# A change to a kernel

A Trainium2 kernel in raw Bass. Each change is traced through the code before it is run; then its result is given, and at the end why.

## The inputs

From the reference program:

~~~python
D_MODEL = 1024
BATCH = 1
SEQ = 256
DEPTH = 1
GRID_W = 64
CTX_LEN = 256
HEAD_DIM = 64
GLA_WIDTH = D_MODEL // 4
RWKV_WIDTH = D_MODEL // 4
SSD_WIDTH = D_MODEL - GLA_WIDTH - RWKV_WIDTH
GLA_HEADS = GLA_WIDTH // HEAD_DIM
GLA_DV = HEAD_DIM
GLA_DK = HEAD_DIM // 2
GLA_KEY_WIDTH = GLA_HEADS * GLA_DK
GLA_GATE_RANK = 16
GLA_GATE_TAU = 16.0
GLA_CHUNK = 16
RWKV_HEADS = RWKV_WIDTH // HEAD_DIM
RWKV_N = HEAD_DIM
RWKV_DECAY_RANK = 32
RWKV_A_RANK = 32
RWKV_GATE_RANK = 64
RWKV_DECAY_SCALE = 0.606531
RWKV_LN_EPS = 64e-5
SSD_HEADS = SSD_WIDTH // HEAD_DIM
SSD_P = HEAD_DIM
SSD_N = 128
SSD_GROUPS = 2
SSD_CONV = 4
SSD_CHUNK = 64
N_EXPERTS = 32
TOP_K = 4
D_FF = D_MODEL
SWIGLU_LIMIT = 7.0
SWIGLU_ALPHA = 1.702
NORM_EPS = 1e-6
GLA_COLS = 2 * GLA_KEY_WIDTH + 2 * GLA_WIDTH + 2 * GLA_GATE_RANK
RWKV_COLS = 3 * RWKV_WIDTH + 2 * RWKV_DECAY_RANK + RWKV_A_RANK + RWKV_GATE_RANK
SSD_XBC = SSD_WIDTH + 2 * SSD_GROUPS * SSD_N
IN_COLS = GLA_COLS + RWKV_COLS + SSD_COLS
~~~

The reference program's inputs, by name, type and shape:

~~~text
x: float32 [1, 256, 1024]
c: float32 [1, 1024]
ctx: float32 [1, 256, 1024]
c_ctx: float32 [1024]
w_ada: float32 [1, 1024, 6144]
b_ada: float32 [1, 6144]
norm1_g: float32 [1, 1024]
norm2_g: float32 [1, 1024]
w_in: float32 [1, 1024, 3280]
gla_gate_w: float32 [1, 2, 16, 128]
gla_gate_b: float32 [1, 2, 128]
gla_norm_g: float32 [1, 4, 64]
rw_mu: float32 [1, 2, 928]
rw_w0: float32 [1, 2, 256]
rw_w2: float32 [1, 2, 32, 256]
rw_a0: float32 [1, 256]
rw_a2: float32 [1, 32, 256]
rw_g2: float32 [1, 64, 256]
rw_kk: float32 [1, 256]
rw_ka: float32 [1, 256]
rw_rk: float32 [1, 4, 64]
rw_lnx_g: float32 [1, 4, 64]
rw_lnx_b: float32 [1, 4, 64]
ssd_conv_w: float32 [1, 4, 1024]
ssd_conv_b: float32 [1, 1024]
ssd_dt_bias: float32 [1, 2, 8]
ssd_a_log: float32 [1, 2, 8]
ssd_d: float32 [1, 8]
ssd_norm_g: float32 [1, 512]
w_out: float32 [1, 1024, 1024]
router_w: float32 [1, 1024, 32]
router_b: float32 [1, 32]
moe_w_gu: float32 [1, 32, 1024, 2048]
moe_b_gu: float32 [1, 32, 2048]
moe_w_down: float32 [1, 32, 1024, 1024]
moe_b_down: float32 [1, 32, 1024]
final_norm_g: float32 [1024]
~~~

## The kernel

This version passes the check below. Parts that the changes do not touch are left out, as marked.

~~~python
from contextlib import ExitStack
import concourse.bass as bass
import numpy as np
from concourse import mybir
from concourse.alu_op_type import AluOpType as ALU
F32 = mybir.dt.float32
I32 = mybir.dt.int32
ACT = mybir.ActivationFunctionType
P = 128
D, L, NT = 1024, 256, 512
KD = D // P
GRID_W = 64
# ... lines 13 to 15 left out
WORDS = 53152
# ... lines 17 to 22 left out
GLA0, RW0, SSD0, DT0 = 0, 800, 1728, 3264
(C_ID, C_TI, C_ONE, C_TIB, C_TX, C_TXB, C_BTI, C_BTX, C_BTIB, C_BTXB, C_HEAD) = range(11)
# ... lines 25 to 31 left out
def constants():
    u, t = np.arange(P)[:, None], np.arange(P)[None, :]
    same = u // 64 == t // 64
    blocks = [u == t, u <= t, u >= 0 * t, u >= t, u < t, u > t, (u <= t) & same, (u < t) & same,
              (u >= t) & same, (u > t) & same, same]
    for b in NC_LEVELS:
        blocks.append((u // (2 * b) == t // (2 * b)) & (u // b % 2 != t // b % 2))
    blocks.append(2.0 * (u == t))
    v = np.arange(2 * P)[None, :]
    wide = (u // 32 == v // 64)
    last = np.zeros((P, P))
    last[:, :64] = np.arange(64)
    last[:, 64] = np.arange(P) % E
    last[:, 65] = (np.arange(P) // E + 1) * SLOTS
    last[:, 66] = last[:, 65]
    last[:, 80:96] = u % 32 == np.arange(16)[None, :]
    last[:, 96:128] = u % 32 == np.arange(32)[None, :]
    small = np.zeros((P, 3 * P))
    r, q = u % 64, np.arange(64)[None, :]
    for i, m in enumerate((r < q, r > q, r <= q, r >= q, r == q)):
        small[:, 64 * i:64 * i + 64] = m
    return np.ascontiguousarray(np.concatenate([np.broadcast_to(b, (P, P)) for b in blocks] + [wide, last, small], 1),
                                dtype=np.float32)
class Rounds:
    def __init__(self, table, full, free):
        self.full, self.free, self.at = full, free, {}
# ... lines 58 to 65 left out
    def claim(self, pe, name):
        g, _, before, _ = self.at[name]
        if before > 0:
            pe.wait_ge(self.free[g], before)
    def filled(self, name, ins):
        ins.then_inc(self.full[self.at[name][0]], 1)
    def arrived(self, eng, name):
        g, value, _, _ = self.at[name]
        eng.wait_ge(self.full[g], value)
    def drained(self, name, ins):
        ins.then_inc(self.free[self.at[name][0]], 1)
    def partly(self, eng, name, parts):
        g, _, before, _ = self.at[name]
        eng.wait_ge(self.free[g], before + parts)
    def emptied(self, eng, name):
        g, _, _, after = self.at[name]
        eng.wait_ge(self.free[g], after)
# ... lines 83 to 98 left out
W_GROUPS = [(SSD0 + 1024, 512, ("B", "C")), (SSD0 + 512, 512, ("xs0", "xs1")), (SSD0, 512, ("z0", "z1")),
            (0, 512, ("gq", "gv")), (512, 288, ("og", "lg")), (RW0, 512, ("rr", "rk")), (RW0 + 512, 416, ("rv", "low"))]
ADA_AFTER = (1, 1, 1, 1, 2, 1, 1, 0, 2, 1, 2, 1, 1, 1)
RECIP_AT = 3
# ... lines 103 to 109 stand in the diff
        t += [("gz", 0, 1)] if n == "rk" else []
        t.append((n, (i + 1) % 3, 1))
    for i in (1, 2):
        t += [(f"ada{i}", 3, 1), (f"mt{i}", 3, 1)]
# ... lines 114 to 187 left out
def hybrid_block(nc, a):
    with ExitStack() as ctx:
        sem = lambda name: ctx.enter_context(nc.semaphore(name))
        arena = ctx.enter_context(nc.sbuf_tensor("arena", [P, WORDS], F32))
        ints = ctx.enter_context(nc.sbuf_tensor("ints", [P, 2 * EXTRA + 8], I32))
        PS = ctx.enter_context(nc.psum_tensor("PS", [P, 8, 512], F32))
        class Area:
            def __init__(self, start, end):
                self.at, self.end = start, end
            def take(self, *shape):
                n = int(np.prod(shape))
                ap = arena[:, self.at:self.at + n]
                self.at += n
                assert self.at <= self.end, (self.at, self.end, shape)
                if len(shape) == 2:
                    ap = ap.rearrange("p (a b) -> p a b", a=shape[0])
                if len(shape) == 3:
                    ap = ap.rearrange("p (a b c) -> p a b c", a=shape[0], b=shape[1])
                if len(shape) == 4:
                    ap = ap.rearrange("p (a b c d) -> p a b c d", a=shape[0], b=shape[1], c=shape[2])
# ... lines 208 to 226 stand in the diff
            slots[s] = keep.take(2048)
        big0 = keep.at - 4096
        u_area = Area(keep.at, WORDS)
# ... lines 230 to 235 left out
        xtok, hT = None, None
        tail = Area(WORDS - 8192, WORDS)
        xtok, hT = tail.take(4, D), tail.take(KD, NT)
# ... lines 239 to 245 stand in the diff
        dtk = sb_.take(4, 16)
        adt, wct, cumc = sb_.take(4, 16), sb_.take(2, 16), sb_.take(4, 16)
# ... lines 248 to 328 left out
        bdn = arena[:, glu_at:glu_at + D]
        ring_start = [slots[q] for q in (0, 6, 8, 10, 2, 4)] + [xT.rearrange("p k t -> p (k t)"), h2T.rearrange("p k t -> p (k t)")]
        ring = [arena[:, ap.offset:ap.offset + 4096] for ap in ring_start]
        full = [sem(f"pair_full{g}") for g in range(4)]
        free = [sem(f"pair_free{g}") for g in range(4)]
        R = Rounds(round_table(), full, free)
# ... lines 335 to 349 stand in the diff
        conv_init, conv_silu = named("conv_init conv_silu")
        dt_abs, dt_exp, dt_ready, ctx_w, xw_ready = named("dt_abs dt_exp dt_ready ctx_w xw_ready")
# ... lines 352 to 360 left out
        sel_ready, selw_ready, gathered, hg_ready, glu_ready, sig_ready, act_ready = named(
            "sel_ready selw_ready gathered hg_ready glu_ready sig_ready act_ready")
# ... lines 363 to 369 stand in the diff
        def o_of(h):
            return h % 2 * 2 + h // 2
# ... lines 372 to 376 left out
        def small_mask(i, *shape):
            m = C[:, C_SMALL:C_SMALL + 3, :].rearrange("p a b -> p (a b)")[:, 64 * i:64 * i + 64]
            for _ in shape:
                m = m.unsqueeze(1)
            return m.to_broadcast([P, *shape, 64])
# ... lines 382 to 388 left out
            return Nv[d][:, d, :, :] if i == 1 else Sh[d][:, i - 2, :, :]
        def chunk_of(i, d):
# ... lines 391 to 397 stand in the diff
        for i, (name, _) in enumerate(PROJ):
            used += [("in", g) for g, (_, _, names) in enumerate(W_GROUPS) if names[-1] == name]
            used += [("ada", n_ada + j) for j in range(ADA_AFTER[i])]
            n_ada += ADA_AFTER[i]
        loads += [streamed(kind, n) for kind, n in (("in", 0), ("in", 1), ("ada", 8), ("ada", 9))]
        loads += [streamed(kind, n + 2) for kind, n in used if n + 2 < (len(W_GROUPS) if kind == "in" else 24)]
        loads += [(2 + n, 1, "out", n) for n in range(4)]
        base = [0] * 14
        holder = [None] * 14
        place, before = {}, {}
        for s, width, kind, n in loads:
            before[kind, n] = sorted({h for h in holder[s:s + width] if h})
            base[s] += 1
# ... lines 411 to 424 stand in the diff
            q = PER * i + s
            return q % RING, m * 3 + q // RING
        def extra_at(j, s):
            return s, j + E * PER // RING
        block = ctx.enter_context(nc.Block())
        @block.sync
        def _(sp):
# ... lines 432 to 481 stand in the diff
            sp.dma_start(bdn[0:E, 0:D], a["moe_b_down"][0]).then_inc(late_in, 16)
            def load_slot(r, e, s):
                src = gu_k[bass.ds(e, 1), s, :, :] if s < 4 else dn_k[bass.ds(e, 1), s - 4, :, :]
                sp.dma_start(ring[r], src.rearrange("a p c -> p (a c)")).then_inc(ring_full[r], 16)
            for q in range(PER * GROUP):
                r, used = q % RING, q // RING
                if used:
                    sp.wait_ge(ring_free[r], used)
                elif r in (4, 5):
                    for x in range(2):
                        sp.wait_ge(slot_free[2 * r - 6 + x], base[2 * r - 6 + x])
                elif r == 6:
                    R.emptied(sp, "n2")
                    sp.wait_ge(h2_ready, 1)
                    R.emptied(sp, "xk0")
                    R.emptied(sp, "xk1")
                elif r == 7:
                    R.arrived(sp, "m5")
                    R.arrived(sp, "fg")
                    R.emptied(sp, "hk0")
                    R.emptied(sp, "hk1")
                load_slot(r, q // PER, q % PER)
            with sp.Fori(1, E // GROUP) as m:
                for i in range(GROUP):
                    for s in range(PER):
                        r, used = ring_at(m, i, s)
                        sp.wait_ge(ring_free[r], used)
                        load_slot(r, m * GROUP + i, s)
            R.emptied(sp, "lst")
            extra = sp.value_load(ints[0:1, 0:1], min_val=0, max_val=EXTRA)
            with sp.If(extra > 0):
                with sp.Fori(0, extra) as j:
                    e = sp.value_load(ints[0:1, bass.ds(j + 8, 1)], min_val=0, max_val=E - 1)
                    for s in range(PER):
                        r, used = extra_at(j, s)
                        sp.wait_ge(ring_free[r], used)
                        load_slot(r, e, s)
            for i in range(2):
                sp.wait_ge(out_ready, i + 1)
                sp.dma_start(a["out"][0, i * P:(i + 1) * P, :], xk[:, i, :]).then_inc(out_done, 16)
# ... lines 522 to 531 stand in the diff
                ins.then_inc(pool_step, 1)
                steps[0] += 1
# ... lines 534 to 536 left out
            for i, b in enumerate((P,) + NC_LEVELS):
# ... lines 538 to 600 left out
            pool.memset(ibase, 0.0).then_inc(zeroed, 1)
        @block.scalar
        def _(act):
            steps = [0]
            def step(ins):
                ins.then_inc(act_step, 1)
                steps[0] += 1
# ... lines 608 to 647 stand in the diff
            act.wait_ge(squares1, 4)
            for i in range(4):
# ... lines 650 to 657 left out
            R.drained("dtp", act.copy(dt_quarters, pair("dtp", 512)))
            conv = {"B": (BT, 4, NT), "C": (CT, 6, L), "xs0": (xsT[:, 0:2, :], 0, NT), "xs1": (xsT[:, 2:4, :], 2, NT)}
            def conv_start(name):
                dst, tile, n = conv[name]
                R.arrived(act, name)
                for j in range(2):
                    act.activation(dst[:, j, :], pair(name)[:, 512 * j:512 * j + n], ACT.Identity,
                                   bias=pc[:, 88 + 60 + tile + j:88 + 61 + tile + j],
                                   scale=pc[:, 88 + 28 + 16 + tile + j:88 + 29 + 16 + tile + j]).then_inc(conv_init, 1)
            def conv_end(name):
                dst, _, n = conv[name]
                R.emptied(act, name)
                act.activation(dst, dst, ACT.Silu).then_inc(conv_silu, 1)
# ... lines 671 to 675 left out
            conv_start("xs1")
            conv_end("xs0")
# ... lines 678 to 684 stand in the diff
            for q in range(2):
# ... lines 686 to 690 left out
            step(act.copy(KQ[:, 0, :], pair("gq")[:, 512 + L:1024]))
            R.drained("gq", act.copy(gkc, pair("gq")[:, 512:512 + L]))
            R.arrived(act, "gv")
            R.drained("gv", act.copy(gvT.rearrange("p a b -> p (a b)"), pair("gv")))
# ... lines 695 to 702 left out
            R.drained("xst0", act.copy(xtk[:, 0:2, :].rearrange("p a b -> p (a b)"), pair("xst0")))
            R.arrived(act, "xst1")
            R.drained("xst1", act.copy(xtk[:, 2:4, :].rearrange("p a b -> p (a b)"), pair("xst1")))
# ... lines 706 to 708 left out
            R.drained("gk", act.copy(gkt.rearrange("p a b -> p (a b)"), pair("gk", 256)))
            R.arrived(act, "gvt")
            R.drained("gvt", act.copy(gvk.rearrange("p a b -> p (a b)"), pair("gvt")))
            R.arrived(act, "gc")
            R.drained("gc", act.copy(gcum.rearrange("p a b -> p (a b)"), pair("gc", 512)))
# ... lines 714 to 716 left out
            R.drained("Bt", act.copy(Btok[:, :, :].rearrange("p a b -> p (a b)"), pair("Bt", 512)))
# ... lines 718 to 721 left out
            for h in range(8):
# ... lines 723 to 742 left out
                if h == 7:
                    R.arrived(act, "rg")
                    R.drained("rg", act.copy(rgt.rearrange("p a b -> p (a b)"), pair("rg", 512)))
# ... lines 746 to 755 left out
            R.drained("rvt", act.copy(Vt.rearrange("p a b -> p (a b)"), pair("rvt")))
# ... lines 757 to 768 left out
            def tokens_out(s):
                for d in range(2):
                    name = f"bk{s}{d}"
                    Q.arrived(act, name)
                    Q.drained(name, act.copy(bt[d][:, s % 2].rearrange("p x k -> p (x k)"), bank(name)))
                for d in range(2):
                    name = f"at{s}{d}"
                    Q.arrived(act, name)
                    Q.drained(name, act.copy(Z[d][:, s % 2, :, 1, :].rearrange("t (p c) k -> t c p k", p=2),
                                             bank(name, 256).rearrange("t (c p k) -> t c p k", c=2, p=2)))
            def values_out(s):
                for d in range(2):
                    name = f"bv{s}{d}"
                    Q.arrived(act, name)
                    Q.drained(name, act.copy(Z[d][:, s % 2, :, 0, :], bank(name, 256).rearrange("t (o v) -> t o v", o=4)))
            def solved_out(s):
                for d in range(2):
                    name = f"qg{s}{d}"
                    Q.arrived(act, name)
                    Q.drained(name, act.copy(QG[d].rearrange("t o x k -> t (o x k)"), bank(name)))
            def updates_out(s):
                for d in range(2):
# ... lines 791 to 794 left out
                    Q.drained(name, act.copy(Nv[d], banks(name, 128)))
# ... lines 796 to 826 left out
            R.drained("m5", act.copy(m5r, pair("m5")))
            R.arrived(act, "fg")
            R.drained("fg", act.copy(fgr, pair("fg")))
# ... lines 830 to 832 left out
            R.drained("xk0", act.copy(xk[:, 0, :], pair("xk0")))
            R.arrived(act, "xk1")
            R.drained("xk1", act.copy(xk[:, 1, :], pair("xk1")))
# ... lines 836 to 844 left out
            R.drained("hk0", act.copy(by_parity(h2k[:, 0, :]), in_pairs(pair("hk0"))))
            R.arrived(act, "hk1")
            R.drained("hk1", act.copy(by_parity(h2k[:, 1, :]), in_pairs(pair("hk1"))))
            act.wait_ge(rt_max, 1)
            act.activation(rt1, rt1, ACT.Exp).then_inc(rt_exp, 1)
            def copy_gathered(half, count, buffer, bank):
                act.wait_ge(gathered, count)
                act.copy(hg[:, buffer, 4 * half:4 * half + 4, :].rearrange("p k t -> p (k t)"), PS[:, bank, :]).then_inc(hg_ready, 1)
# ... lines 853 to 855 left out
            def copy_actT(n, half, src):
                act.wait_ge(actT_done, n * 2 + (half + 1))
                act.copy(actT[:, 2 * half:2 * half + 2].rearrange("p a b c -> p (a b c)"), src).then_inc(actT_ready, 1)
            def copy_selT(n, buffer):
                act.wait_ge(selT_done, n + 1)
                act.copy(SW[:, buffer, :], PS[:, 3, 0:L]).then_inc(sw_ready, 1)
            def expert(m, i, gathers):
# ... lines 863 to 872 left out
                act.copy(ye, PS[:, 3, :]).then_inc(ye_ready, 1)
            def extra_expert(j):
                n = j + E
                act.wait_ge(gathered, j + (E + 1))
                act.copy(hg[:, 0, 0:4, :].rearrange("p k t -> p (k t)"), PS[:, 2, :]).then_inc(hg_ready, 1)
# ... lines 878 to 884 left out
                act.copy(ye, PS[:, 3, :]).then_inc(ye_ready, 1)
# ... lines 886 to 904 left out
        def level_out(dve, i, step, settle):
            for part, h0 in (("a", 0), ("b", 2)):
# ... lines 907 to 910 left out
                src = level_blocks(i, part)
                if i == 1:
                    ins = dve.tensor_copy(blocks[:, :, 1:3, :], src)
                else:
                    mask = Cb(C_LEVEL + i - 2).bitcast(I32).unsqueeze(1).unsqueeze(1).to_broadcast([P, 2, 2, P])
                    ins = dve.copy_predicated(blocks[:, :, 0:4:3, :], mask, src)
                R.drained(f"l{i}{part}", ins)
        @block.vector
        def _(dve):
            steps = [0]
            def step(ins):
                ins.then_inc(vec_step, 1)
                steps[0] += 1
            def settle():
                dve.wait_ge(vec_step, steps[0])
# ... lines 926 to 936 stand in the diff
            dve.tensor_scalar(small[:, 4:8], small[:, 0:4], 1.0 / D, EPS, ALU.mult, ALU.add).then_inc(var1, 1)
            dve.wait_ge(root_ready, 1)
            run(dve.reciprocal(small[:, 12:16], small[:, 8:12]))
            dve.wait_ge(ident_in, 16)
            for i in range(4):
                dve.tensor_scalar(diagR[:, i, :], Cb(C_ID), small[:, 12 + i:13 + i], None, ALU.mult).then_inc(diag_ready, 1)
            def modulation(i):
                R.arrived(dve, f"ada{i}")
                if i:
                    R.arrived(dve, f"mt{i - 1}")
                R.drained(f"ada{i}", dve.tensor_copy(modrow, pair(f"ada{i}", 512)))
                R.arrived(dve, f"mt{i}")
                R.drained(f"mt{i}", dve.tensor_tensor(
                    mod[:, 16 * i:16 * i + 16, :].rearrange("p (j c) s -> p j c s", j=4),
                    pair(f"mt{i}", 512).rearrange("p (c j r) -> p j c r", c=4, j=4)[:, :, :, 0:2],
                    pc[:, 16 * i:16 * i + 16].rearrange("p (j c) -> p j c", j=4).unsqueeze(3).to_broadcast([P, 4, 4, 2]), ALU.add))
                R.emptied(dve, f"mt{i}")
            modulation(0)
            dve.scalar_tensor_tensor(out=A1, in0=mod[:, 8:16, :], scalar=1.0,
                                     in1=pc[:, 64:72].unsqueeze(2).to_broadcast([P, 8, 2]),
                                     op0=ALU.add, op1=ALU.mult).then_inc(mod_ready, 1)
            dve.wait_ge(mod_ready, 1)
            for i in range(4):
# ... lines 960 to 963 left out
                ins = dve.tensor_scalar(hT[:, k, L:NT], pair(f"h{i}")[:, 512 + L:1024], A1[:, k, 0:1], mod[:, k, 0:1],
# ... lines 965 to 971 stand in the diff
            for b in range(2):
                step(dve.tensor_copy(dcol[64 * b:64 * b + 64, :], dall[64 * b:64 * b + 64, b:8:2]))
# ... lines 974 to 976 left out
            def add_neighbours(dst, src, n, taps, name, last):
                work = []
                for off, wgt in taps:
                    for d_, s_ in zip(rows_of(dst, n), rows_of(src, n)):
                        w = d_.shape[2]
                        lo, hi = max(0, -off), w - max(0, off)
                        work.append((d_[:, :, lo:hi], s_[:, :, lo + off:hi + off], wgt))
                for i, (d_, s_, wgt) in enumerate(work):
# ... lines 985 to 990 left out
            for i, name in enumerate(("B", "C", "xs0", "xs1")):
                dst, tile, n = conv[name]
# ... lines 993 to 1021 left out
            for i, name in enumerate(("rr", "rk", "rv", "low")):
                R.arrived(dve, name)
                for j, (dst, m, n) in enumerate(shifted[name]):
                    c = 2 * i + j
                    src = pair(name)[0:m, 512 * j:512 * j + n]
# ... lines 1027 to 1092 left out
            def gather_heads(q):
                R.arrived(dve, f"yp{q}")
                R.drained(f"yp{q}", dve.scalar_tensor_tensor(out=cat[:, 4 + q, :], in0=xsT[:, q, L:NT], scalar=dcol[:, q:q + 1],
# ... lines 1096 to 1263 left out
            def outputs_out(s):
                for d in range(2):
# ... lines 1266 to 1271 left out
                    dst = oT[:, :, cols].rearrange("p c (q t) -> p q c t", q=2)
# ... lines 1273 to 1312 left out
            flat = lambda ap: ap.rearrange("p a b -> p (a b)")
            R.drained("rm", dve.scalar_tensor_tensor(out=flat(oT), in0=pair("rm", 512), scalar=-1.0 / 64, in1=flat(oT), op0=ALU.mult, op1=ALU.add))
            R.emptied(dve, "rm")
            dve.tensor_tensor(osq, flat(oT), flat(oT), ALU.mult).then_inc(squares_ready, 1)
# ... lines 1317 to 1320 left out
            run(dve.tensor_tensor(flat(oT), flat(oT), bon_tmp, ALU.mult))
# ... lines 1322 to 1328 left out
            for j in range(8):
                step(dve.tensor_scalar(dg[:, j, :], Cb(C_ID), mod[:, 40 + j, 0:1], None, ALU.mult))
                ins = dve.tensor_scalar(dg[:, 8 + j, :], Cb(C_ID), pc[:, 80 + j:81 + j], None, ALU.mult)
                if j < 7:
                    step(ins)
# ... lines 1334 to 1339 stand in the diff
                                                   in1=xT[:, k, :], op0=ALU.mult, op1=ALU.add)
                    if j < 3:
# ... lines 1342 to 1346 left out
            dve.tensor_tensor(sq2, flat(xT), flat(xT), ALU.mult).then_inc(squares_ready, 1)
            R.arrived(dve, "n2")
            R.drained("n2", dve.tensor_scalar(r2, pair("n2", L), 1.0 / D, EPS, ALU.mult, ALU.add))
            dve.wait_ge(root_ready, 3)
            run(dve.reciprocal(r2, r2))
            for k in range(KD):
                dve.scalar_tensor_tensor(out=h2T[:, k, :], in0=xT[:, k, :], scalar=A2[:, k:k + 1], in1=r2,
                                         op0=ALU.mult, op1=ALU.mult).then_inc(h2_scaled, 1)
            R.arrived(dve, "rt")
            R.drained("rt", dve.tensor_tensor(lgt, pair("rt", 64).rearrange("p (a b) -> p a b", a=2), rbb.unsqueeze(1).to_broadcast([P, 2, E]), ALU.add))
# ... lines 1357 to 1367 left out
            src, dst = rt4, spos
            for sh in (1, 2, 4, 8, 16):
                step(dve.tensor_tensor(dst[:, :, sh:E], src[:, :, sh:E], src[:, :, 0:E - sh], ALU.add))
                run(dve.tensor_copy(dst[:, :, 0:sh], src[:, :, 0:sh]))
                src, dst = dst, src
# ... lines 1373 to 1399 left out
            dve.wait_ge(zeroed, 2)
# ... lines 1401 to 1477 left out
            dve.tensor_scalar(small[:, 16:18], small[:, 16:18], 1.0 / D, EPS, ALU.mult, ALU.add).then_inc(f_var, 1)
# ... lines 1479 to 1483 left out
        def _(pe):
            owed = []
            def mm(out, lhsT, rhs, start=True, stop=True, skip=False):
                ins = pe.matmul(out, lhsT, rhs, start=start, stop=stop, skip_group_check=skip)
                return ins
            def pay(ins):
                if owed:
                    ins.then_inc(owed.pop(0), 1)
# ... lines 1492 to 1511 stand in the diff
                if n % 8 == 0:
                    R.claim(pe, f"ada{i}")
# ... lines 1514 to 1525 stand in the diff
            def modulation_columns(i):
                R.emptied(pe, f"ada{i}")
                R.claim(pe, f"mt{i}")
                for c in range(4):
                    ins = pe.transpose(pair(f"mt{i}")[:, c * P:c * P + P], modrow[:, c * P:c * P + P], ident)
# ... lines 1531 to 1536 left out
                if n >= 4:
                    stay_busy("h0", BUSY_ADA)
# ... lines 1539 to 1545 stand in the diff
                    k = 2 * i + j
                    for t in range(4):
                        ins = mm(pair(f"h{i}")[:, 512 * j + t * P:512 * j + t * P + P], xtok[:, t, k * P:k * P + P], diagR[:, t, :])
                        if not (j == 1 and t == 3):
                            pay(ins)
                R.filled(f"h{i}", ins)
# ... lines 1552 to 1558 stand in the diff
                ins = mm(pair("dtp")[32 * j:32 * j + 32, 0:512], w, hT[:, k, :], start=k < 4, stop=k >= 4, skip=True)
            R.filled("dtp", ins)
            pe.wait_ge(consts_in, 16)
# ... lines 1562 to 1566 left out
            tiles, n_ada, n_name = dict(PROJ), 8, 0
            for g, (c0, w, names) in enumerate(W_GROUPS):
                s, nth = place["in", g]
                wt = w_in_tile(g)
                pe.wait_ge(slot_full[s], 16 * nth)
                for name in names:
                    R.claim(pe, name)
                    work = tiles[name]
                    for j, (col, m, lat) in enumerate(work):
                        n = L if lat else NT
                        for k in range(KD):
                            ins = mm(pair(name)[0:m, 512 * j:512 * j + n], wt[:, k, col - c0:col - c0 + m], hT[:, k, NT - n:NT],
# ... lines 1579 to 1596 left out
            pe.wait_ge(consts_in, 16)
# ... lines 1598 to 1727 left out
            for i in range(9):
                if i:
                    pe.wait_ge(lk_ready, i)
                src = KQ if i == 0 else lk[:, (i - 1) % 2, :].rearrange("p (x t) -> p x t", x=2)
                for part, h0 in (("a", 0), ("b", 2)):
                    R.claim(pe, f"l{i}{part}")
                    for s in range(2):
                        t = 1 - s if i == 1 else s
                        for hh in range(2):
                            rows = slice(32 * (h0 + hh), 32 * (h0 + hh) + 32)
# ... lines 1738 to 1805 left out
            def tokens(s):
# ... lines 1807 to 1977 left out
            def project(i, tiles_k):
                for k in tiles_k:
                    s, nth = place["out", k // 2]
                    if i == 0 and k % 2 == 0:
                        pe.wait_ge(slot_full[s], 16 * nth)
# ... lines 1983 to 2064 left out
            def scatter(buffer, ts, last=False):
                for t in ts:
                    for half in range(2):
                        rows = slice(64 * half, 64 * half + 64)
# ... lines 2069 to 2169 left out
                    extra_expert(j)
            pe.wait_ge(ye_ready, extra + (E + 1))
# ... lines 2172 to 2188 stand in the diff
    aps["out"] = nc.dram_tensor("out_0", (1, L, D), F32, kind="ExternalOutput").ap()
    hybrid_block(nc, aps)
    return run_bass_kernel_spmd(nc, [arrays], core_ids=[0]).results[0]["out_0"]
~~~

## The check

Each version is built for the chip and then run in the instruction-level simulator with its race detector on. The run must end, and the outputs must be finite and agree with the reference within bounds. A version can fail by a data race, a semaphore race, a deadlock, NaN or inf, wrong values, a read of memory that it has not written, or a refusal by the build. The simulator fills memory that was never written with NaN and refuses most reads of bytes that still belong to an earlier tile.

## Change 1, to the kernel above

~~~diff
--- before.py
+++ after.py
@@ -103,7 +103,7 @@
 BUSY_ADA = 5
 TILE_ORDER = ((0, 1, 2, 3), (1, 0, 3, 2))
 def round_table():
-    t = [("x0", 0, 1), ("x1", 1, 1), ("prm", 2, 1), ("ada0", 3, 1), ("mt0", 0, 1)]
+    t = [("ada0", 3, 1), ("mt0", 0, 1)]
     t += [(f"h{i}", i % 2 + 2, 2) for i in range(4)]
     t += [("dtp", 0, 1), ("dt", 1, 1)]
     for i, (n, _) in enumerate(PROJ):
@@ -208,19 +208,22 @@
                 return ap
         keep = Area(0, WORDS)
         C = keep.take(C_N, P)
-        pc = keep.take(162)
+        prm = keep.take(170)
+        pc, dall = prm[:, 0:162], prm[:, 162:170]
+        mats_at = keep.at
         w0b, gbb = keep.take(512), keep.take(256)
         dtb, alog, rbb = keep.take(16), keep.take(16), keep.take(E)
         W2A, gwb, g2w = keep.take(512), keep.take(256), keep.take(256)
         dtw_at = keep.at
         dtw, rtw = keep.take(KD, 16), keep.take(KD, E)
+        mats = arena[:, mats_at:keep.at]
         dtw_and_next = arena[:, dtw_at:dtw_at + KD * 16 + 16]
         csil = keep.take(KD, 32)
         modrow = keep.take(512)
         mod = keep.take(48, 2)
         A1, A2 = keep.take(KD, 2), keep.take(KD)
         small = keep.take(64)
-        muc, dall, dcol = keep.take(8), keep.take(8), keep.take(4)
+        muc, dcol = keep.take(8), keep.take(4)
         xT, cat = keep.take(KD, L), keep.take(KD, L)
         slots = [None] * 14
         for s in (2, 3, 4, 5, 0, 1):
@@ -239,7 +242,6 @@
         for s in range(2):
             slots[12 + s] = hT.rearrange("p k t -> p (k t)")[:, 2048 * s:2048 * s + 2048]
         sa = Area(scratch0, WORDS - 8192)
-        prow = sa.take(2, P)
         diagR = sa.take(4, P)
         sb_ = Area(scratch0, WORDS - 8192 + 4096)
         xtk, Btok = sb_.take(4, 512), sb_.take(2, 256)
@@ -335,15 +337,15 @@
         bank_full = [sem(f"bank_full{g}") for g in range(8)]
         bank_free = [sem(f"bank_free{g}") for g in range(8)]
         Q = Rounds(rwkv_round_table(), bank_full, bank_free)
+        named = lambda names: [sem(n) for n in names.split()]
         ident_in = sem("ident_in")
-        consts_in, rows_in, x_in, mats_in = sem("consts_in"), sem("rows_in"), sem("x_in"), sem("mats_in")
+        consts_in, params_in, x_in, mats_in, xT_in = named("consts_in params_in x_in mats_in xT_in")
         late_in = sem("late_in")
         zeroed = sem("zeroed")
         slot_full = {s: sem(f"slot_full{s}") for s in (0, 1, 2, 3, 4, 5, 12, 13)}
         ring_full = [sem(f"ring_full{r}") for r in range(RING)]
         ring_free = [sem(f"ring_free{r}") for r in range(RING)]
         slot_free = {s: sem(f"slot_free{s}") for s in (0, 1, 2, 3, 4, 5, 12, 13)}
-        named = lambda names: [sem(n) for n in names.split()]
         vec_step, act_step, moe_vec = named("vec_step act_step moe_vec")
         pool_step, kk_norm = named("pool_step kk_norm")
         silu_c, squares1, var1, root_ready, diag_ready, mod_ready = named("silu_c squares1 var1 root_ready diag_ready mod_ready")
@@ -363,7 +365,6 @@
         ye_ready, selT_done, sw_ready, scattered, y_init = named("ye_ready selT_done sw_ready scattered y_init")
         actT_done, actT_ready, te_ready, extra_pos = named("actT_done actT_ready te_ready extra_pos")
         y_read, f_sq, f_var, out_ready, out_done = named("y_read f_sq f_var out_ready out_done")
-        N_ROWS, N_MATS = 22, 18
         def pair(name, n=1024):
             g = R.group(name)
             return PS[:, 2 * g:2 * g + 2, :].rearrange("p a b -> p (a b)")[:, 0:n]
@@ -391,7 +392,7 @@
             return i % 2 if d == 0 else 1 - i % 2
         def Cb(i, n=1):
             return C[:, i:i + n, :].rearrange("p a b -> p (a b)")
-        loads = [(n if n < 6 else n + 6, 1, "ada", n) for n in range(8)]
+        loads = [(s, 2, "ada", 2 * m) for m, s in enumerate((0, 2, 4, 12))]
         def streamed(kind, n):
             return (2 * ((n + 1) % 2), 2, "in", n) if kind == "in" else (4 + n % 2, 1, "ada", n)
         used, n_ada = [], 8
@@ -411,14 +412,14 @@
             place[kind, n] = (s, base[s])
             for q in range(s, s + width):
                 holder[q] = (s, base[s])
+        for n in range(0, 8, 2):
+            place["ada", n + 1] = place["ada", n]
         def w_in_tile(n):
             s = place["in", n][0]
             lo = {0: big0, 2: big0 - 8192}[s]
             w = W_GROUPS[n][1]
             return arena[:, lo:lo + KD * w].rearrange("p (k c) -> p k c", k=KD)
-        w_ada_k = a["w_ada"][0].rearrange("(k p) c -> k p c", p=P)
-        w_in_k = a["w_in"][0].rearrange("(k p) c -> p k c", p=P)
-        w_out_k = a["w_out"][0].rearrange("(k p) c -> p k c", p=P)
+        w_in_at = [sum(P * KD * w for _, w, _ in W_GROUPS[:g]) for g in range(len(W_GROUPS))]
         gu_k = a["moe_w_gu"][0].rearrange("e (j p i) c -> e j p (i c)", p=P, i=2)
         dn_k = a["moe_w_down"][0].rearrange("e (j p i) c -> e j p (i c)", p=P, i=4)
         def ring_at(m, i, s):
@@ -432,50 +433,38 @@
             def slot_wait(kind, n):
                 for s, count in before[kind, n]:
                     sp.wait_ge(slot_free[s], count)
-            sp.dma_start(Cb(C_ID), a["consts"][:, 0:P]).then_inc(ident_in, 16)
-            sp.dma_start(xtok[:, 0:2, :], a["ctx"][0].rearrange("(i p) d -> p i d", p=P)).then_inc(x_in, 16)
-            sp.dma_start(xtok[:, 2:4, :], a["x"][0].rearrange("(i p) d -> p i d", p=P)).then_inc(x_in, 16)
             def load_ada(n):
                 s = place["ada", n][0]
                 slot_wait("ada", n)
-                sp.dma_start(slots[s], w_ada_k[n % 8, :, n // 8 * 2048:n // 8 * 2048 + 2048]).then_inc(slot_full[s], 16)
+                if n < 8:
+                    first = arena[:, slots[s].offset:slots[s].offset + 4096]
+                    sp.dma_start(first, a["ada_first"][n // 2].rearrange("p k c -> p (k c)")).then_inc(slot_full[s], 16)
+                else:
+                    sp.dma_start(slots[s], a["ada_rest"][n - 8]).then_inc(slot_full[s], 16)
+            sp.dma_start(prm, a["params"]).then_inc(params_in, 16)
+            sp.dma_start(Cb(C_ID), a["consts"][:, 0:P]).then_inc(ident_in, 16)
+            for n in (0, 2, 4):
+                load_ada(n)
+            sp.dma_start(xtok, a["tokens"]).then_inc(x_in, 16)
+            load_ada(6)
+            sp.dma_start(mats, a["mats"]).then_inc(mats_in, 16)
             sp.dma_start(Cb(1, C_N - 1), a["consts"][:, P:]).then_inc(consts_in, 16)
-            sp.wait_ge(rows_in, 16 * N_ROWS)
-            for n in range(8):
-                load_ada(n)
-            sp.wait_ge(zeroed, 1)
-            def mats(dst, src):
-                sp.dma_start(dst, src).then_inc(mats_in, 16)
-            def spread(dst, src):
-                mats(dst, src.partition_broadcast(P))
-            for d in range(2):
-                spread(w0b[:, 256 * d:256 * d + 256], a["rw_w0"][0, d, :])
-                spread(gbb[:, P * d:P * d + P], a["gla_gate_b"][0, d, :])
-                spread(dtb[:, 8 * d:8 * d + 8], a["ssd_dt_bias"][0, d, :])
-                spread(alog[:, 8 * d:8 * d + 8], a["ssd_a_log"][0, d, :])
-                mats(W2A[32 * d:32 * d + 32, 256 * d:256 * d + 256], a["rw_w2"][0, d])
-                mats(gwb[16 * d:16 * d + 16, P * d:P * d + P], a["gla_gate_w"][0, d])
-            spread(rbb, a["router_b"][0])
-            spread(dall, a["ssd_d"][0])
-            mats(W2A[64:96, 0:256], a["rw_a2"][0])
-            mats(g2w[0:64, :], a["rw_g2"][0])
-            mats(dtw[:, :, :], a["w_in"][0].rearrange("(k p) c -> p k c", p=P)[:, :, DT0:DT0 + 16])
-            mats(rtw[:, :, :], a["router_w"][0].rearrange("(k p) c -> p k c", p=P))
-            for s, _, kind, n in loads[8:]:
+            for s, _, kind, n in loads[4:]:
                 if kind == "in":
-                    c0, w, _ = W_GROUPS[n]
+                    size = KD * W_GROUPS[n][1]
                     slot_wait("in", n)
-                    sp.dma_start(w_in_tile(n), w_in_k[:, :, c0:c0 + w]).then_inc(slot_full[s], 16)
+                    sp.dma_start(w_in_tile(n).rearrange("p k c -> p (k c)"), a["w_in"][w_in_at[n]:w_in_at[n] + P * size].rearrange("(p x) -> p x", p=P))\
+                        .then_inc(slot_full[s], 16)
                 elif kind == "ada":
                     load_ada(n)
+            sp.dma_start(xT, a["xT"]).then_inc(xT_in, 16)
             sp.wait_ge(gla_done, 1)
             for n in range(4):
                 if n == 2:
                     sp.wait_ge(rw_in, 8)
                 s = place["out", n][0]
                 slot_wait("out", n)
-                sp.dma_start(slots[s].rearrange("p (k c) -> p k c", k=2), w_out_k[:, 2 * n:2 * n + 2, :])\
-                    .then_inc(slot_full[s], 16)
+                sp.dma_start(slots[s], a["w_out"][n]).then_inc(slot_full[s], 16)
             sp.wait_ge(cat_ready, 1)
             for x in range(2):
                 sp.dma_start(bgrow[32 * x:32 * x + E, :], a["moe_b_gu"][0, :, FF * x:FF * x + FF]).then_inc(late_in, 16)
@@ -522,10 +511,7 @@
             sp.wait_ge(out_done, 32)
         @block.gpsimd
         def _(pool):
-            pool.memset(csil, 0.0)
-            pool.memset(prow[:, :, :], 0.0)
-            pool.memset(W2A[0:64, :], 0.0)
-            pool.memset(gwb[0:32, :], 0.0).then_inc(zeroed, 1)
+            pool.memset(csil, 0.0).then_inc(zeroed, 1)
             B = lambda i: pc[:, 88 + i:89 + i]
             steps = [0]
             def run(ins):
@@ -608,40 +594,13 @@
             def settle():
                 act.wait_ge(act_step, steps[0])
             act.wait_ge(zeroed, 1)
-            ra_, rb_ = prow[:, 0, :], prow[:, 1, :]
-            def rows(dst, src):
-                act.dma_start(dst, src).then_inc(rows_in, 16)
-            rows(ra_[0:48, :], a["b_ada"][0].rearrange("(r p) -> r p", p=P))
-            rows(ra_[48:56, :], a["c"][0].rearrange("(r p) -> r p", p=P))
-            rows(ra_[56:64, :], a["c_ctx"].rearrange("(r p) -> r p", p=P))
-            rows(ra_[64:72, :], a["norm1_g"][0].rearrange("(r p) -> r p", p=P))
-            rows(ra_[72:80, :], a["norm2_g"][0].rearrange("(r p) -> r p", p=P))
-            rows(ra_[80:88, :], a["final_norm_g"].rearrange("(r p) -> r p", p=P))
-            for i in range(2):
-                mu = a["rw_mu"][0, i, :]
-                rows(rb_[8 * i:8 * i + 6, :], mu[0:768].rearrange("(r p) -> r p", p=P))
-                rows(rb_[8 * i + 6:8 * i + 7, 0:96], mu[768:864].rearrange("(r p) -> r p", r=1))
-                rows(rb_[8 * i + 7:8 * i + 8, 0:64], mu[864:928].rearrange("(r p) -> r p", r=1))
-            rows(rb_[16:18, :], a["rw_a0"][0].rearrange("(r p) -> r p", p=P))
-            rows(rb_[18:20, :], a["rw_kk"][0].rearrange("(r p) -> r p", p=P))
-            rows(rb_[20:22, :], a["rw_ka"][0].rearrange("(r p) -> r p", p=P))
-            rows(rb_[22:24, :], a["rw_rk"][0].rearrange("(r b) n -> r (b n)", b=2))
-            rows(rb_[24:26, :], a["rw_lnx_g"][0].rearrange("(r b) n -> r (b n)", b=2))
-            rows(rb_[26:28, :], a["rw_lnx_b"][0].rearrange("(r b) n -> r (b n)", b=2))
-            rows(rb_[28:60, :], a["ssd_conv_w"][0].rearrange("j (t p) -> (j t) p", p=P))
-            rows(rb_[60:68, :], a["ssd_conv_b"][0].rearrange("(r p) -> r p", p=P))
-            rows(rb_[68:72, :], a["ssd_norm_g"][0].rearrange("(r p) -> r p", p=P))
-            rows(rb_[72:74, :], a["gla_norm_g"][0].rearrange("(r b) n -> r (b n)", b=2))
-            R.emptied(act, "prm")
+            act.wait_ge(params_in, 16)
             act.activation(csil[:, :, 0:2].rearrange("p k s -> p s k"), pc[:, 48:64].rearrange("p (s k) -> p s k", s=2), ACT.Silu)\
                .then_inc(silu_c, 1)
-            act.wait_ge(x_in, 32)
+            act.wait_ge(x_in, 16)
             for i in range(4):
                 act.activation((cat, xsT)[i // 2].rearrange("p k t -> p (k t)")[:, 1024 * (i % 2):1024 * (i % 2) + 1024], xtok[:, i, :], ACT.Square,
                                accum_out=small[:, i:i + 1]).then_inc(squares1, 1)
-            for i in range(2):
-                R.arrived(act, f"x{i}")
-                R.drained(f"x{i}", act.copy(xT[:, 4 * i:4 * i + 4, :].rearrange("p a b -> p (a b)"), pair(f"x{i}")))
             act.wait_ge(var1, 1)
             act.activation(small[:, 8:12], small[:, 4:8], ACT.Sqrt).then_inc(root_ready, 1)
             act.wait_ge(mod_ready, 1)
@@ -678,7 +637,7 @@
             conv_end("xs1")
             act.wait_ge(dt_abs, 1)
             step(act.activation(dtmp[:, 1, :], dtmp[:, 0, :], ACT.Exp))
-            act.wait_ge(mats_in, 16 * N_MATS)
+            act.wait_ge(mats_in, 16)
             act.activation(ea, alog, ACT.Exp).then_inc(dt_exp, 1)
             settle()
             act.activation(dtmp[:, 2, :], dtmp[:, 1, :], ACT.Ln, bias=1.0).then_inc(dt_exp, 1)
@@ -926,11 +885,8 @@
             def run(ins):
                 step(ins)
                 settle()
-            R.arrived(dve, "prm")
-            step(dve.tensor_copy(pc[:, 0:88], pair("prm")[:, 0:88]))
-            R.drained("prm", dve.tensor_copy(pc[:, 88:162], pair("prm")[:, 128:202]))
             B = lambda i, n=1: pc[:, 88 + i:88 + i + n]
-            R.emptied(dve, "prm")
+            dve.wait_ge(params_in, 16)
             run(dve.tensor_tensor(muc, B(0, 8), B(8, 8), ALU.add))
             step(dve.tensor_scalar(muc, muc, -1.0, 1.0, ALU.mult, ALU.add))
             dve.wait_ge(squares1, 4)
@@ -965,7 +921,7 @@
                                         ALU.mult, ALU.add)
                 R.drained(f"h{i}", ins)
             R.arrived(dve, "dt")
-            dve.wait_ge(mats_in, 16 * N_MATS)
+            dve.wait_ge(mats_in, 16)
             R.drained("dt", dve.tensor_tensor(dtk, pair("dt", 64).rearrange("p (a b) -> p a b", a=4),
                                               dtb.unsqueeze(1).to_broadcast([P, 4, 16]), ALU.add))
             R.emptied(dve, "dt")
@@ -1334,6 +1290,7 @@
             ins.then_inc(dg_ready, 1)
             for i in range(2):
                 R.arrived(dve, f"w{i}")
+                dve.wait_ge(xT_in, 16)
                 for j in range(4):
                     k = 4 * i + j
                     ins = dve.scalar_tensor_tensor(out=xT[:, k, :], in0=pair(f"w{i}")[:, L * j:L * j + L], scalar=mod[:, 16 + k, 0:1],
@@ -1492,20 +1449,9 @@
                 return ins
             def stay_busy(name, n):
                 for _ in range(n):
-                    pe.matmul(pair(name)[:, 0:P], Cb(C_ID), Cb(C_ONE), start=True, stop=True)
+                    pe.matmul(pair(name)[:, 0:P], ident, ident, start=True, stop=True)
             ident = Cb(C_ID)
             pe.wait_ge(ident_in, 16)
-            pe.wait_ge(x_in, 32)
-            for i in range(2):
-                R.claim(pe, f"x{i}")
-                for j in range(4):
-                    k = 4 * i + j
-                    for t in range(2):
-                        ins = pe.transpose(pair(f"x{i}")[:, L * j + t * P:L * j + t * P + P], xtok[:, 2 + t, k * P:k * P + P], ident)
-                R.filled(f"x{i}", ins)
-            pe.wait_ge(rows_in, 16 * N_ROWS)
-            pe.transpose(pair("prm")[:, 0:88], prow[0:88, 0, :], ident[0:88, 0:88])
-            R.filled("prm", pe.transpose(pair("prm")[:, 128:202], prow[0:74, 1, :], ident[0:74, 0:74]))
             pe.wait_ge(silu_c, 1)
             def modulation(n):
                 i = n // 8
@@ -1514,12 +1460,14 @@
                 s, nth = place["ada", n]
                 pe.wait_ge(slot_full[s], 16 * nth)
                 for j in range(4):
-                    ins = mm(pair(f"ada{i}")[32 * j:32 * j + 32, 0:512], csil[:, n % 8, :], slots[s][:, 512 * j:512 * j + 512],
+                    at = slots[s].offset + 512 * j + (2048 * (n % 2) if n < 8 else 0)
+                    ins = mm(pair(f"ada{i}")[32 * j:32 * j + 32, 0:512], csil[:, n % 8, :], arena[:, at:at + 512],
                              start=n % 8 == 0, stop=n % 8 == 7, skip=True)
                     if j < 3:
                         pay(ins)
                 if n % 8 < 7:
-                    ins.then_inc(slot_free[s], 1)
+                    if n >= 8 or n % 2:
+                        ins.then_inc(slot_free[s], 1)
                 else:
                     R.filled(f"ada{i}", ins)
                     owed.append(slot_free[s])
@@ -1539,7 +1487,7 @@
             modulation_columns(0)
             stay_busy("h0", 2 * BUSY_ADA)
             pe.wait_ge(diag_ready, 4)
-            pe.wait_ge(x_in, 32)
+            pe.wait_ge(x_in, 16)
             for i in range(4):
                 R.claim(pe, f"h{i}")
                 for j in range(2):
@@ -1552,7 +1500,7 @@
             for i in range(4):
                 R.emptied(pe, f"h{i}")
             R.claim(pe, "dtp")
-            pe.wait_ge(mats_in, 16 * N_MATS)
+            pe.wait_ge(mats_in, 16)
             for k in range(KD):
                 j = k % 4
                 w = dtw_and_next[:, 16 * k:16 * k + 32]
@@ -2172,17 +2120,51 @@
             pe.wait_ge(sw_ready, extra + (E + 1))
             for t in range(2):
                 scatter(1, (t,), last=True).then_inc(scattered, 1)
-_INS = ["x", "c", "ctx", "c_ctx", "w_ada", "b_ada", "norm1_g", "norm2_g", "w_in", "gla_gate_w", "gla_gate_b", "gla_norm_g",
-        "rw_mu", "rw_w0", "rw_w2", "rw_a0", "rw_a2", "rw_g2", "rw_kk", "rw_ka", "rw_rk", "rw_lnx_g", "rw_lnx_b",
-        "ssd_conv_w", "ssd_conv_b", "ssd_dt_bias", "ssd_a_log", "ssd_d", "ssd_norm_g", "w_out", "router_w", "router_b",
-        "moe_w_gu", "moe_b_gu", "moe_w_down", "moe_b_down", "final_norm_g"]
+_KEPT = ["moe_w_gu", "moe_b_gu", "moe_w_down", "moe_b_down"]
+def lay_out(inputs):
+    one = {name: np.asarray(value)[0] for name, value in inputs.items() if name not in ("c", "c_ctx", "final_norm_g")}
+    rows = lambda v: np.asarray(v).reshape(-1, P)
+    def padded(v):
+        r = np.zeros((1, P), np.float32)
+        r[0, :v.shape[0]] = v
+        return r
+    columns = [rows(one["b_ada"]), rows(inputs["c"]), rows(inputs["c_ctx"]), rows(one["norm1_g"]), rows(one["norm2_g"]),
+               rows(inputs["final_norm_g"])]
+    for mu in one["rw_mu"]:
+        columns += [rows(mu[0:768]), padded(mu[768:864]), padded(mu[864:928])]
+    columns += [rows(one[n]) for n in ("rw_a0", "rw_kk", "rw_ka", "rw_rk", "rw_lnx_g", "rw_lnx_b", "ssd_conv_w", "ssd_conv_b",
+                                       "ssd_norm_g", "gla_norm_g")]
+    spread = lambda v: np.broadcast_to(np.asarray(v).reshape(1, -1), (P, np.asarray(v).size))
+    params = np.concatenate([np.concatenate(columns, 0).T, spread(one["ssd_d"])], 1)
+    by_rows = lambda w: w.reshape(KD, P, -1).transpose(1, 0, 2)
+    w2a, gw, g2 = np.zeros((P, 512), np.float32), np.zeros((P, 256), np.float32), np.zeros((P, 256), np.float32)
+    for d in range(2):
+        w2a[32 * d:32 * d + 32, 256 * d:256 * d + 256] = one["rw_w2"][d]
+        gw[16 * d:16 * d + 16, P * d:P * d + P] = one["gla_gate_w"][d]
+    w2a[64:96, 0:256] = one["rw_a2"]
+    g2[0:64] = one["rw_g2"]
+    w_in, w_ada = one["w_in"], one["w_ada"]
+    flat = lambda w: by_rows(w).reshape(P, -1)
+    mats = np.concatenate([spread(one["rw_w0"]), spread(one["gla_gate_b"]), spread(one["ssd_dt_bias"]), spread(one["ssd_a_log"]),
+                           spread(one["router_b"]), w2a, gw, g2, flat(w_in[:, DT0:DT0 + 16]), flat(one["router_w"])], 1)
+    tokens = np.concatenate([one["ctx"], one["x"]], 0).reshape(4, P, D).transpose(1, 0, 2)
+    xT = one["x"].T.reshape(KD, P, L).transpose(1, 0, 2)
+    ada = by_rows(w_ada)
+    laid = dict(consts=constants(), params=params, mats=mats, tokens=tokens, xT=xT,
+                ada_first=np.stack([ada[:, 2 * m:2 * m + 2, 0:2048] for m in range(4)]),
+                ada_rest=np.stack([ada[:, n % 8, n // 8 * 2048:n // 8 * 2048 + 2048] for n in range(8, 24)]),
+                w_in=np.concatenate([flat(w_in[:, c0:c0 + w]).reshape(-1) for c0, w, _ in W_GROUPS]),
+                w_out=by_rows(one["w_out"]).reshape(P, 4, 2 * D).transpose(1, 0, 2))
+    laid = {name: np.ascontiguousarray(value, dtype=np.float32) for name, value in laid.items()}
+    for name in _KEPT:
+        laid[name] = np.ascontiguousarray(inputs[name])
+    return laid
 def kernel(**inputs):
     import concourse.bacc as bacc
     from concourse.bass_utils import run_bass_kernel_spmd
     nc = bacc.Bacc("TRN2", target_bir_lowering=False, num_devices=1)
     arrays, aps = {}, {}
-    sent = {name: np.ascontiguousarray(inputs[name]) for name in _INS}
-    sent["consts"] = constants()
+    sent = lay_out(inputs)
     for name, value in sent.items():
         arrays[f"in_{name}"] = value
         aps[name] = nc.dram_tensor(f"in_{name}", value.shape, mybir.dt.from_np(value.dtype), kind="ExternalInput").ap()
~~~

### Trace

1. The diff, in order.
 - `round_table`: x0, x1, prm leave PSUM groups 0, 1, 2.
 - SBUF: `prm` of 170 words holds `pc` and `dall`; `mats` is one view from `w0b` through `rtw`; `prow` goes, so `diagR` moves to `scratch0`.
 - Semaphores: `rows_in` goes; `params_in` and `xT_in` come; `named` moves up.
 - `loads`: four double-width ada loads at slots 0, 2, 4, 12; `place` of odd n is copied; packed `w_in_at`.
 - SP: new load order, contiguous sources, a late xT DMA.
 - Pool: one memset. ACT: row DMAs and x copies go. DVE: prm copies go, `xT_in` wait added.
 - PE: x and prm transposes go; `stay_busy` uses `ident`; ada operand and release change.
 - Host: `lay_out`.

2. Sizes. Before: pc 162, muc 8, dall 8, dcol 4, total 182. After: 170 + 8 + 4 = 182. Slot and scratch starts are unchanged. The span of `mats` is 512+256+16+16+32+512+256+256+128+256 = 2240 words. The host concatenation is 512+256+16+16+32, then w2a 512, gw 256, g2 256, 8*16 = 128, 8*32 = 256, also 2240 and in the same order. `dtw_and_next` runs 16 words into `rtw`, inside the same DMA.

3. Do the `params` columns match `pc`? b_ada 48, c 8, c_ctx 8, and three norms of 8 give 88. Then mu is 2*(6+1+1) = 16; a0, kk, ka, rk, lnx_g, lnx_b are 2 each, 12; conv_w 32, conv_b 8, ssd_norm 4, gla_norm 2: 74. The old transposes filled pc[0:88] and pc[88:162] from rows in that order. `ssd_d` adds 8, at 162:170, which is `dall`. The short mu rows are padded with zeros, as the memset of `prow` did. It matches.

4. Zeroing. `W2A[0:64]` and `gwb[0:32]` lost their memsets; w2a and gw start as `np.zeros`, with blocks at 32d/256d and 16d/128d, and a2 at rows 64:96, as before. `zeroed` still gets one increment after csil and a later one at ibase, so `dve.wait_ge(zeroed, 2)` is still met.

5. Who orders readers of `pc`? ACT waits `params_in` 16 before its silu, and DVE waits it before `muc`. PE starts modulation only after `silu_c`, so signals derived from it follow the DMA too. Pool's first read of `pc` lies in left-out lines. Any ACT or DVE signal that formerly covered `pc` was posted after the prm copies, and now comes after the `params_in` wait. ACT, DVE and PE all wait `mats_in` 16, which is exactly one DMA. `x_in` is likewise one DMA of 16. The Trainium skill's DMA page says only the full 16 means that all data has landed; these waits use it.

6. Slots by hand. Allocation order 2,3,4,5,0,1 makes pairs (2,3), (4,5), (0,1) adjacent; 12 and 13 are the two halves of hT. Each 4096-word load fits its pair and misses xtok, which precedes hT in `tail`. First: n=0 has s=0, place (0,1), words 0:2048. n=1 copies (0,1), adds 2048 and waits slot_full[0] >= 16. Middle: n=5 has s=4, adds 2048 and increments slot_free[4] to 1. Last: n=7 has s=12, fills ada0 and queues slot_free[12]. Even n below 8 release nothing, so no half is freed while the odd chunk is unread.

7. Could a streamed load wait for a count that never comes? After the first loads, holder[0]=holder[1]=(0,1), holder[2]=holder[3]=(2,1), holder[4]=holder[5]=(4,1). in 0 at slot 2 waits slot_free[2] >= 1, given by n=3. in 1 waits slot_free[0] >= 1, given by n=1. ada 8 and ada 9 both wait slot_free[4] >= 1, given by n=5. ada 8's own increment comes later on PE, so it cannot stand in for n=5's. ada 9 is place (5,1), and slot_full[5] reaches 16 with it.

8. End of slot counts. Out n sits at 2+n. base[3] is now 1, from out 1; base[5] is eight odd ada loads plus out 3, 9. The ring's waits for r=4,5 use these bases. Slot 3 loses exactly ada 3's release and slot 5 exactly ada 5's, so counts and bases fall together. No printed line waits on slot_free[13].

9. Source layouts. `ada_first[m]` holds k=2m, 2m+1 and columns 0:2048, which matches csil[:, n]. `ada_rest[n-8]` keeps n%8 and n//8. The W_GROUPS widths sum to 3264; each block is P rows of KD*w, and `w_in_at` is the prefix sum in that order. `w_out` becomes [4, P, 2048], covering k=2n, 2n+1. tokens puts ctx in 0:2 and x in 2:4. xT[p,k,t] is x[t,128k+p], as the removed transposes made it.

10. PSUM. mt0 is now first in group 0, ada0 in group 3, h0 in group 2, dt in group 1, so `before` is computed as 0 for these. h1 still claims group 3 after ada0 drains. Can a reader meet banks that only x0, x1 or prm had filled? mt0 transposes fill 4*128 = 512 columns, ada0 fills four 32-partition quadrants of 512, and dtp does the same. The dt fill is left out; its reader uses 64 columns and correct values already required that they be written. `stay_busy("h0")` writes an otherwise empty group, with identity data after `ident_in`; `ident` is bound before any call.

11. The late xT DMA. The removed ACT copies made xT live from the start, so no scratch use can overlap it before w0. SP issues it after the streamed loads and before `gla_done`; none of its waits needs DVE's w0. DVE waits `xT_in` 16 before the first read-modify-write of xT. Ring slot 7 reuses h2T and slot 6 reuses xT only after n2, xk0 and xk1 are emptied, behind those writes.

12. `diagR` at scratch0:512 lies within the words of the later `xtk`, as 256:768 did. The squares that ACT puts in `xsT` finish before DVE builds `diagR`, since DVE waits `squares1` 4. The words 0:256 now carry diagR instead of prow; the first sb_ buffer there, xtk, is filled long after the h matmuls.

13. Weighing: no printed count, layout or order breaks. The riskiest new access is PE's read of the paired ada loads with a shared release; it closes with `if n >= 8 or n % 2` and the copied `place`. The residue is left-out lines that might name removed items or slot 13. The forecast is a pass.

Verdict before the run: it passes the check (chance of passing: 87 in 100).

### Result

The version passed the check. It also gave the right result on a Trainium2 chip.

## Why change 1 passed

A near version read memory that it had not written, or went out of bounds:

~~~text
RuntimeError: Attempt to read data for sbuf tensor arena (id: 6) accessed memory that's uninitialized
~~~

From that version to this one:

~~~diff
--- before.py
+++ after.py
@@ -1450,5 +1450,5 @@
             def stay_busy(name, n):
                 for _ in range(n):
-                    pe.matmul(pair(name)[:, 0:P], Cb(C_ID), Cb(C_ONE), start=True, stop=True)
+                    pe.matmul(pair(name)[:, 0:P], ident, ident, start=True, stop=True)
             ident = Cb(C_ID)
             pe.wait_ge(ident_in, 16)
~~~

The easiest place to break is the filler matmul in `stay_busy`. The change moves `sp.dma_start(Cb(1, C_N - 1), a["consts"][:, P:])` behind four paired ada loads, `tokens` and `mats`; before, it was issued ahead of all ada loads. `C_ONE` is block 2, inside that late transfer. PE runs `stay_busy("h0", BUSY_ADA)` from `n >= 4` and `stay_busy("h0", 2 * BUSY_ADA)` after `modulation_columns(0)`, while its first printed `pe.wait_ge(consts_in, 16)` comes only after `dtp`. Nothing printed makes PE wait for `C_ONE` before those fillers.

The new operands are both `ident`, which is `Cb(C_ID)`, covered by `pe.wait_ge(ident_in, 16)`. The near version differs only in reading `Cb(C_ONE)`, and its message reports an uninitialized read of `arena`; it names no instruction, so the first `n >= 4` filler is the likely reader. The old kernel had the same operand without a printed `consts_in` wait; only the early issue, ahead of the ada loads whose `slot_full` PE awaits, protected it.

The rule, from the checker's message, is that every byte such a matmul reads must be written first, even for a discarded result: `h0` is later rewritten with `start=True`.

The trace in hindsight. The forecast was right. Step 10 decided it, with "identity data after `ident_in`", but it never set the moved consts transfer against the old `Cb(C_ONE)` operand, so the real risk closed in passing.

Step 11 is incomplete where it says "slot 7 reuses h2T and slot 6 reuses xT only after n2, xk0 and xk1 are emptied": those waits, with `h2_ready`, stand at r == 6; r == 7, which SP reaches after them, also waits for `m5` and `fg` arrived and `hk0` and `hk1` emptied.

Step 13 named the paired ada release as riskiest; the near run points to the filler operand. Step 5 (Pool's first read of `pc`), step 10 (the `dt` fill) and step 11 (earlier uses of xT) leaned on left-out lines. The pass settles these for the simulator, and the chip run gave the right result.

To carry over. When a change moves a constants load later in the DMA order, check every reader of those bytes, filler matmuls with discarded results included, for a wait that proves that load complete before its first read.
